# A change to a kernel

A Trainium2 kernel in raw Bass. Each change is traced through the code before it is run; then its result is given, and at the end why.

## The inputs

From the reference program:

~~~python
D_MODEL = 1024
BATCH = 1
SEQ = 512
DEPTH = 1
DEC_BATCH = 8
DEC_SEQ = 8
PAST_LEN = 4096
PAGE_SIZE = 128
HG_HEADS = 8
HG_DK = D_MODEL // HG_HEADS
HG_DV = HG_DK
HG_WIDTH = HG_HEADS * HG_DK
HG_CHUNK = 32
NSA_HEADS = 16
NSA_HD = D_MODEL // NSA_HEADS
NSA_KV_HEADS = 4
NSA_GROUP = NSA_HEADS // NSA_KV_HEADS
NSA_WIDTH = NSA_HEADS * NSA_HD
KV_WIDTH = NSA_KV_HEADS * NSA_HD
N_NSA_BRANCH = 3
CMP_BLOCK = 32
SEL_BLOCK = 64
SEL_TOPK = 8
WINDOW = 512
Q_BLOCK = 128
SEL_Q_BLOCK = 64
FORCE_BONUS = 1.0e4
ATT_SCALE = NSA_HD ** -0.5
N_BRANCH = 2
D_FF = 2816
CONV_W = 3
EPS = 1e-6
NEG = -1e30
IN_SPLITS = (HG_WIDTH,) * 4 + (NSA_WIDTH,) + (KV_WIDTH,) * 6 + (NSA_HEADS * N_NSA_BRANCH, N_BRANCH * D_MODEL)
IN_COLS = sum(IN_SPLITS)
IN_OFFSETS = [int(o) for o in np.cumsum(IN_SPLITS)[:-1]]
kernel_name = 'hybrid_hgrn2_nsa_convffn_step'
_drawn_inputs = setup_inputs
def setup_inputs(seed: int = 0) -> dict:
    key = jax.random.key(seed)
    ks = jax.random.split(key, 24)
    f32 = jnp.float32
    n_pages = PAST_LEN // PAGE_SIZE
    n_used = DEC_BATCH * n_pages
    n_pool = (5 * n_used + 3) // 4
    wb = min(WINDOW, PAST_LEN)
    nrm = lambda k, shape, s: jax.random.normal(k, shape, f32) * s
    page_table = jax.random.permutation(ks[0], n_pool)[:n_used].reshape(DEC_BATCH, n_pages).astype(jnp.int32)
    return {
        'x_prompt': nrm(ks[1], (BATCH, SEQ, D_MODEL), 1.0),
        'x_sample': nrm(ks[2], (DEC_BATCH, DEC_SEQ, D_MODEL), 1.0),
        'cache_cmp_kv': nrm(ks[3], (DEPTH, n_pool, PAGE_SIZE, 2, NSA_KV_HEADS, NSA_HD), 1.0),
        'cache_sel_kv': nrm(ks[4], (DEPTH, n_pool, PAGE_SIZE, 2, NSA_KV_HEADS, NSA_HD), 1.0),
        'page_table': page_table,
        'state_win_kv': nrm(ks[5], (DEPTH, DEC_BATCH, wb, 2, NSA_KV_HEADS, NSA_HD), 1.0),
        'state_hgrn': nrm(ks[6], (DEPTH, DEC_BATCH, HG_HEADS, HG_DK, HG_DV), 0.5),
        'state_conv': nrm(ks[7], (DEPTH, DEC_BATCH, CONV_W - 1, 2 * D_FF), 1.0),
        'w_in': nrm(ks[8], (DEPTH, D_MODEL, IN_COLS), D_MODEL ** -0.5),
        'hg_lb_logits': nrm(ks[9], (DEPTH + 1, HG_WIDTH), 0.1),
        'hg_norm_g': 1.0 + nrm(ks[10], (DEPTH, HG_DV), 0.05),
        'w_out': nrm(ks[11], (DEPTH, D_MODEL, D_MODEL), D_MODEL ** -0.5),
        'w_up': nrm(ks[12], (DEPTH, D_MODEL, 2 * D_FF), D_MODEL ** -0.5),
        'conv_w': nrm(ks[13], (DEPTH, CONV_W, 2 * D_FF), 0.5),
        'conv_b': nrm(ks[14], (DEPTH, 2 * D_FF), 0.01),
        'w_down': nrm(ks[15], (DEPTH, D_FF, D_MODEL), D_FF ** -0.5),
        'g_pre_mix': 1.0 + nrm(ks[16], (DEPTH, D_MODEL), 0.05),
        'g_post_mix': 1.0 + nrm(ks[17], (DEPTH, D_MODEL), 0.05),
        'g_pre_ffn': 1.0 + nrm(ks[18], (DEPTH, D_MODEL), 0.05),
        'g_post_ffn': 1.0 + nrm(ks[19], (DEPTH, D_MODEL), 0.05),
    }
def setup_inputs(seed=0):
    import zlib
    import numpy as np
    out = dict(_drawn_inputs(seed))
    spreads = {}
    factors = {'conv_b': 6.082}
    for name, (base, spread) in spreads.items():
        noise = np.random.default_rng([zlib.crc32(name.encode()), seed]).standard_normal(out[name].shape)
        drawn = base * np.exp(spread * noise) if base else spread * noise
        out[name] = __import__('jax').numpy.asarray(drawn.astype(out[name].dtype))
    for name, factor in factors.items():
        out[name] = (out[name] * factor).astype(out[name].dtype)
    return out
~~~

## The kernel

This version passes the check below. Parts that the changes do not touch are left out, as marked.

~~~python
import numpy as np
import concourse.bass as bass
from concourse import mybir
from contextlib import ExitStack
F32 = mybir.dt.float32
BF16 = mybir.dt.bfloat16
U32 = mybir.dt.uint32
I32 = mybir.dt.int32
ALU = mybir.AluOpType
ACT = mybir.ActivationFunctionType
AX = mybir.AxisListType
P = 128
D = 1024
T = 512
SB = 8
ST = 8
S = SB * ST
N = T + S
NHF = N // 2
KD = D // P
PT = T // P
TT = PT + 1
# ... lines 23 to 25 left out
NCH = T // CH
CPT = P // CH
NH, G, R, HD = 16, 4, 4, 64
KV = G * HD
BR = 3
CB = 32
PB = T // CB
# ... lines 33 to 49 left out
U_KT = U_KV + 15
# ... lines 51 to 58 left out
B_MG = B_NG + 1
B_WO = B_MG + 8
B_UP = B_WO + 4
B_DN = B_UP + NF
DN_T = [(0, 4), (4, 4), (8, 4), (12, 4), (16, 4), (20, 2)]
# ... lines 64 to 70 stand in the diff
def wait(eng, semaphore, value):
    if value > 0:
        eng.wait_ge(semaphore, value)
def build(nc, x_p, x_s, cache_c, cache_s, ptab, win_kv, st_hg, st_cv, w_in, lb_lg, hg_g, w_out, w_up,
          conv_w, conv_b, w_down, g_pm, g_qm, g_pf, g_qf,
          y_p, y_s, cmp_p, cmp_s, sel_p, sel_s, win_p, win_s, hgo_p, hgo_s, cv_p, cv_s):
    ctx = ExitStack()
    with ctx:
# ... lines 79 to 82 left out
        ident = sb("ident", [P, P])
# ... lines 84 to 88 left out
        hmask = sb("hmask", [P, P])
        hmask_s = sb("hmask_s", [S, S])
        scanm = sb("scanm", [P, N])
# ... lines 92 to 94 left out
        avm = sb("avm", [P, PT, R, CB])
# ... lines 96 to 130 left out
        def view(n, start=None):
            a = at[0] if start is None else start
            at[0] = a + n
            assert at[0] <= M, (at[0], M)
            return mem[:, a:a + n]
        hT = view(KD * N).rearrange("p (k n) -> p k n", n=N)
        a_ohg = at[0]
        ohg = view(KD * N).rearrange("p (k n) -> p k n", n=N)
# ... lines 139 to 149 left out
        qb, gb, eb, rb, fb, xb = [[view(N) for _ in range(2)] for _ in range(6)]
        vt = [view(TT * P).rearrange("p (i c) -> p i c", c=P) for _ in range(2)]
        vm = [view(CPT * P).rearrange("p (c v) -> p c v", v=P) for _ in range(PT)]
        vms = view(SB * P).rearrange("p (b v) -> p b v", v=P)
        att = view(T).rearrange("p (i t) -> p i t", t=P)
        att_s = view(S)
        ktok = view(T).rearrange("p (i t) -> p i t", t=P)
        ktok_s = view(P)
        dec = [view(NCH + SB) for _ in range(2)]
        st = view((NCH + 1) * P).rearrange("p (c v) -> p c v", v=P)
        s0s = [view(SB * P).rearrange("p (b v) -> p b v", v=P) for _ in range(2)]
        s1s = view(SB * P).rearrange("p (b v) -> p b v", v=P)
        at[0] = a_h
        xt = [view(D) for _ in range(TT)]
        xn = [view(D) for _ in range(2)]
# ... lines 165 to 168 left out
        onsa = view(KD * N).rearrange("p (k n) -> p k n", n=N)
        kT = view(4 * N).rearrange("p (b g n) -> p b g n", b=2, g=2)
        kcz = view(4 * PB).rearrange("p (g e c) -> p g e c", g=2, e=2)
        qbd = view(SB * 2 * S).rearrange("p (b g q) -> p b g q", b=SB, g=2)
# ... lines 173 to 175 left out
        nqT = view(KD * N).rearrange("p (k n) -> p k n", n=N)
        pr = [[view(T) for _ in range(2)] for _ in range(2)] + [[view(T), scanm[:, 0:T]]]
        pT = [[view(T).rearrange("p (j t) -> p j t", t=P) for _ in range(2)] for _ in range(2)]
        pcw = view(NH * PB).rearrange("p (h c) -> p h c", c=PB)
        pcm = view(NH * CB).rearrange("p (h c) -> p h c", c=CB)
        pcT = [view(T).rearrange("p (g t) -> p g t", t=P), avm.rearrange("p i r c -> p (i r c)").rearrange("p (g t) -> p g t", t=P)]
        at[0] = a_d
        SELW = NPG * P + S
        SCW = SELW + WIN + S
        sc = [view(SCW), None]
        nr = NSLOT * KD * WB // (PGC * KV)
# ... lines 187 to 193 stand in the diff
        osb = view(SB * HD).rearrange("p (b d) -> p b d", b=SB)
        kcs = view(2 * P).rearrange("p (g n) -> p g n", g=2)
# ... lines 196 to 202 stand in the diff
        a_x1 = a_kvt - SB * 2 * KV
        at[0] = a_x1
        x1 = view(TT * D).rearrange("p (i c) -> p i c", c=D)
        gqm, gqf = view(D), view(D)
        a_f = at[0]
        xr = [view(D) for _ in range(2)]
        hn = [view(D) for _ in range(2)]
        assert at[0] <= a_r
        at[0] = a_r + KD * N
        mgb = [view(N) for _ in range(2)]
        junk2 = view(D)
        wtail = view(D)
        mgb += [view(N) for _ in range(2)]
# ... lines 216 to 218 left out
        gT = view(NF * N).rearrange("p (j n) -> p j n", n=N)
        EXS = 2 + T
        EXT = EXS + SB * (ST + 2)
        ext = [[view(EXT) for _ in range(2)] for _ in range(2)]
        CVW = EXT - 2
        cva = [[view(EXT) for _ in range(2)] for _ in range(2)]
        sge = [view(EXT) for _ in range(2)]
        cog = [view(2 * (2 + 2 * SB)) for _ in range(2)]
# ... lines 227 to 232 left out
        s1w = [weights4(avm[:, :, :, :].rearrange("p i r c -> p (i r c)")), weights4(pnew[:, :, :].rearrange("p b q -> p (b q)"))]
        s2w = [weights4(scanm[:, 0:4 * P]), weights4(gqm[:, 0:4 * P])]
# ... lines 235 to 242 left out
        ps = ctx.enter_context(nc.psum_tensor("ps", [P, 8, 512], F32))
# ... lines 244 to 318 left out
        pg_k = [sem(f"pg_k{i}") for i in range(NKR)]
        pg_g = [sem(f"pg_g{i}") for i in range(NKR)]
        pg_v = [sem(f"pg_v{i}") for i in range(NVR)]
        ek_ok = sem("ek_ok")
        ekT_ok = sem("ekT_ok")
        es_ok = sem("es_ok")
        esc_ok = sem("esc_ok")
# ... lines 326 to 330 left out
        epT_ok = sem("epT_ok")
        epv_ok = sem("epv_ok")
# ... lines 333 to 342 left out
        c10_ok = sem("c10_ok")
# ... lines 344 to 445 left out
        def ext_n1(e):
            return e[:, 2 + NHF:2 + T], e[:, EXS:EXT].rearrange("p (b t) -> p b t", t=ST + 2)[:, :, 2:2 + ST]
# ... lines 448 to 452 left out
        cbank = ps[:, 7, :]
        obank = ps[:, 6, :]
        block = ctx.enter_context(nc.Block())
        STEPS = [(i, gp, r, br) for i in range(PT) for gp in range(2) for r in range(R) for br in range(2)]
# ... lines 457 to 461 left out
        def lands(ring, pages, window):
            n = []
            for kq in range(SB * (NPC + 1)):
                n.append((n[kq - ring] if kq >= ring else 0) + 16 * (pages if kq % (NPC + 1) < NPC else window))
            return n
        kland, gland = lands(NKR, PGC - len(K_POOL), 1), lands(NKR, len(K_POOL), 0)
        vland = lands(NVR, PGC, 1)
        def v_used(kq):
            bb, cc = divmod(kq - NVR, NPC + 1)
            return NC * bb + cc + 1
# ... lines 472 to 474 left out
        def _(sp):
            def weights(b):
                if b >= NSLOT:
                    sp.wait_ge(*block_used(b - NSLOT))
                for dst, src in wcols(b):
                    sp.dma_start(dst, src).then_inc(w_in_s[b % NSLOT], 16)
# ... lines 481 to 503 left out
            def e_load(kq, what, pages):
                b, c = divmod(kq, NPC + 1)
                ring, sems = ((kring, pg_k), (vring, pg_v))[what]
                slot, signal = ring[kq % len(ring)], sems[kq % len(ring)]
                if c == NPC:
                    sp.dma_start(slot, winr[b].rearrange("(j p) h c -> p j h c", p=P)[:, :, what, :]).then_inc(signal, 16)
                    return
                i = b * NPG + c * PGC + pages[0]
# ... lines 512 to 517 left out
            K_SP = [j for j in range(PGC) if j not in K_POOL]
# ... lines 519 to 521 left out
                e_load(kq, 0, K_SP)
            sp.wait_ge(pv_ok, NU)
            sp.wait_ge(qbd_ok, 1)
            for s in range(NC * SB + LAG):
                b, c = divmod(s + KAHEAD, NC)
# ... lines 527 to 533 stand in the diff
                    kq = b * (NPC + 1) + c
                    if kq >= NVR:
# ... lines 536 to 542 stand in the diff
            weights(B_MG + NKR // 2)
            sp.wait_ge(eo_ok, SB)
            sp.wait_ge(ons_ok, 1)
            sp.dma_start(gqm, g_qm.to_broadcast([P, D])).then_inc(par_in, 16)
            sp.dma_start(gqf, g_qf.to_broadcast([P, D])).then_inc(par_in, 16)
            sp.dma_start(cvi, st_cv.rearrange("l b w c -> (l b w) c")).then_inc(cvi_in, 16)
            for b in range(B_MG + NKR // 2 + 1, B_UP):
# ... lines 550 to 567 left out
        def _(pool):
# ... lines 569 to 573 left out
            for v, x in ((ident, 0.0), (ones, 1.0), (penf, 0.0), (hmask, 1.0), (hmask_s, 1.0), (scanm, 1.0),
# ... lines 575 to 582 left out
            sel(ident[:, :], [[-1, P]], 0, 1, 1.0, ALU.not_equal)
            sel(penf[:, :], [[-1, P]], 0, 1, NEG)
            sel(hmask[:, :], [[1, P]], 0, -1, 0.0)
            sel(hmask_s[:, :], [[1, S]], 0, -1, 0.0)
            c(g.memset(scanm[:, 0:T].rearrange("p (c t) -> p c t", t=CH)[:, :, 0:1], 0.0))
            c(g.memset(scanm[:, T:N].rearrange("p (c t) -> p c t", t=ST)[:, :, 0:1], 0.0))
# ... lines 589 to 594 left out
            sel(hmask[:, :].rearrange("p (c t) -> p c t", t=CH), [[-CH, CPT], [0, CH]], 0, 1, 0.0)
# ... lines 596 to 601 left out
            def gather(n):
                for _ in range(n):
# ... lines 604 to 606 left out
                    b, q = divmod(k, 8)
# ... lines 608 to 644 left out
            def e_gather(kq):
                b, c = divmod(kq, NPC + 1)
                for j in K_POOL:
                    i = b * NPG + c * PGC + j
                    pool.indirect_dma_start(kring[kq % NKR][:, j, :], None, pool_rows,
                                            bass.IndirectOffsetOnAxis(sidx[:, i:i + 1], 0)).then_inc(pg_g[kq % NKR], 16)
# ... lines 651 to 653 left out
            for m, (i, gp, r, br) in enumerate(STEPS):
# ... lines 655 to 657 left out
                g.tensor_scalar(v, v, ssm[:, m % 4, 1:2], gate[:, i, BR * h + 1 + br:BR * h + 2 + br], ALU.mult, ALU.mult)\
                    .then_inc(pn_ok[1], 1)
            pool.wait_ge(pv_ok, NU)
            pool.wait_ge(qbd_ok, 1)
            for s in range(NC * SB + LAG):
                b, c = divmod(s + KAHEAD, NC)
# ... lines 664 to 670 stand in the diff
                b = B_MG + q
                a11, a12, a21, a22 = wquads(b)
                pool.wait_ge(w_in_s[b % NSLOT], landed[b])
                if q >= 2:
# ... lines 675 to 700 left out
            for j in range(NF):
# ... lines 702 to 704 left out
                for a in range(2):
                    e, o = ext[j % 2][a], cog[j % 2][:, a * NCO:(a + 1) * NCO]
                    g.tensor_copy(o[:, 0:2], e[:, T:T + 2])
# ... lines 708 to 716 left out
        def _(act):
# ... lines 718 to 754 left out
            def h_v(h):
# ... lines 756 to 759 left out
                a.activation(vt[h % 2][0:S, PT, :], ps[0:S, b0 + 1, 0:P], ACT.Copy).then_inc(vt_ok, 1)
# ... lines 761 to 766 left out
            def h_ktok(h):
# ... lines 768 to 770 left out
                a.activation(ktok_s[0:S, :], ps[0:S, 6, 0:P], ACT.Copy).then_inc(ktok_ok, 1)
            def h_osq(h):
                act.wait_ge(o_ok, h + 1)
                a.activation(fb[h % 2][:, 0:T], ps[:, 7, :], ACT.Square)
                a.activation(fb[h % 2][:, T:N], ps[:, 6, 192:192 + S], ACT.Square).then_inc(osq_ok, 1)
# ... lines 776 to 830 left out
            for u in range(U_KT, U_CM):
                br, gp = divmod(u - U_KT, 2)
                unit(u)
                a.activation(kT[:, br, gp, 0:T], ps[:, 2 * (u % 2), :], ACT.Copy)
                a.activation(kT[:, br, gp, T:N], ps[:, 2 * (u % 2) + 1, 0:S], ACT.Copy).then_inc(kT_ok, 1)
            for u in range(U_NQ, U_NG):
                unit(u)
                a.activation(halves(nqT[:, u - U_NQ, :]), pu(u), ACT.Copy, scale=SCALE).then_inc(nq_ok, 1)
# ... lines 839 to 845 left out
            def c_evac(i):
# ... lines 847 to 849 left out
                a.activation(pcT[i % 2], ps[:, 7, :].rearrange("p (g t) -> p g t", t=P), ACT.Copy).then_inc(cpT_ok, 1)
            c_exp(0)
            for n in range(NU + TLAG):
# ... lines 853 to 861 left out
                if m >= 0:
# ... lines 863 to 867 left out
                    a.activation(pT[m % 2][0][:, 0:i + 1, :], ps[:, 4, 0:(i + 1) * P].rearrange("p (j t) -> p j t", t=P),
                                 ACT.Copy).then_inc(pT_ok[0], 1)
                if n % NQ == NQ - 3 and n < NU - 3:
                    c_exp(n // NQ + 1)
            def e_c2(b):
                act.wait_ge(c1_ok, b + 1)
                a.activation(kcs, cbank[:, 0:2 * P].rearrange("p (g n) -> p g n", g=2), ACT.Copy, scale=1.0 / CB).then_inc(c2_ok, 1)
            def e_c5(b):
                act.wait_ge(c4_ok, b + 1)
# ... lines 877 to 885 stand in the diff
                        act.wait_ge(enm_ok, b + 1)
                    for q, (o, n) in enumerate(PIECES[k]):
                        v = sc[b % 2][:, o:o + n]
                        ins = a.activation(v, v, ACT.Exp, bias=est[:, b % 2, 12 + (q > 0):13 + (q > 0)],
                                           accum_out=est[:, b % 2, 14 + k + (q > 0):15 + k + (q > 0)])
                if 4 in ks:
                    ins.then_inc(eex_ok, 1)
# ... lines 893 to 895 left out
            e_c2(0)
            e_c5(0)
            e_c7(0)
            for s in range(NC * SB + LAG):
# ... lines 900 to 930 stand in the diff
                wait(act, mg_v, 5 * (q - 1) + 2)
                a.activation(p1b, ps[:, 0, 0:NHF], ACT.Copy).then_inc(mg_a, 1)
                act.wait_ge(mp, 7 * q + 4)
                wait(act, u_hT, 2 * (q - 1))
# ... lines 935 to 938 left out
                a.activation(m0[:, NHF:N], m0[:, NHF:N], ACT.Sigmoid).then_inc(mge_ok, 1)
            a.preload_act_table_set("natural_log_exp_and_others")
            for i in range(TT):
# ... lines 942 to 947 left out
                else:
                    a.activation(wtail[0:S, 0:512], ps[0:S, 2 * w, :], ACT.Copy)
                    link(a.activation(wtail[0:S, 512:D], ps[64:64 + S, 2 * w, :], ACT.Copy))
# ... lines 951 to 956 left out
            for x in range(2):
                for y in range(2):
                    a.activation(ext[x][y][:, 0:2], ones[:, 0:2], ACT.Copy, scale=0.0)
            def f_out(j):
                act.wait_ge(cot_ok, j + 1)
                a.activation(cvo.rearrange("p (a c) -> p a c", a=2)[:, :, j * P:(j + 1) * P],
                             ps[0:NCO, 6 + j % 2, 0:2 * P].rearrange("p (a c) -> p a c", a=2), ACT.Copy).then_inc(cvo_ok, 1)
# ... lines 964 to 971 left out
            for j in range(NF):
# ... lines 973 to 975 left out
                for x in range(2):
                    es = ext[j % 2][x][:, EXS:EXT].rearrange("p (b t) -> p b t", t=ST + 2)
                    a.activation(es[:, :, 0:2], hist(j, x).rearrange("p (b w) -> p b w", w=2), ACT.Copy)
                act.wait_ge(pp, 7 * j + 1)
                a.activation(e0[:, 2:2 + NHF], ps[:, 0, 0:NHF], ACT.Copy).then_inc(up_a, 1)
# ... lines 981 to 984 left out
                a.activation(e0[:, 2:2 + NHF], ps[:, 0, 0:NHF], ACT.Copy).then_inc(up_a, 1)
# ... lines 986 to 995 left out
            for h in range(2):
                for i in range(TT):
                    n = TR[i]
                    bank = (TT * h + i) % 8
                    act.wait_ge(dn_ok, TT * h + i + 1)
                    wait(act, fo_ok, TT * h + i)
                    if i == PT:
                        rows = fo[0:n, i, :] if h == 0 else ftail[0:n]
                        a.activation(rows[:, 0:256], ps[0:n, bank, 0:256], ACT.Copy)
                        link(a.activation(rows[:, 256:512], ps[64:64 + n, bank, 0:256], ACT.Copy))
                        k = 0 if h == 0 else 3
                        a.activation(junk3[0:n, 0:512], rows, ACT.Square, accum_out=st_ss[0:n, k, i:i + 1]).then_inc(fo_ok, 1)
                    elif h == 0:
                        a.activation(junk3[0:n, 0:512], ps[0:n, bank, :], ACT.Square, accum_out=st_ss[0:n, 0, i:i + 1])
                        a.activation(fo[0:n, i, :], ps[0:n, bank, :], ACT.Copy).then_inc(fo_ok, 1)
                    else:
                        a.activation(junk3[0:n, 0:512], ps[0:n, bank, :], ACT.Square, accum_out=st_ss[0:n, 3, i:i + 1]).then_inc(fo_ok, 1)
# ... lines 1013 to 1016 left out
        def _(dve):
# ... lines 1018 to 1036 left out
            def tile_out(i, pairn, gcol, count):
                n = TR[i]
                dve.wait_ge(xtr_ok, count)
                src = ps[:, 2 * pairn:2 * pairn + 2, :].rearrange("p a (k n) -> p (a k) n", n=P)[:, :, 0:n]
# ... lines 1041 to 1200 left out
            for gp in range(2):
                for e in range(2):
                    for r in range(R):
                        src = nqT[64 * e:64 * e + 64, 4 * gp + r, T:N].rearrange("p (b t) -> p b t", t=ST)
# ... lines 1205 to 1228 left out
            def heads_out(m):
                i, gp, r, _ = STEPS[m]
# ... lines 1231 to 1238 left out
            for n in range(NU + VLAG + 1):
# ... lines 1240 to 1248 left out
                if 0 <= m < NU:
                    i, gp, r, br = STEPS[m]
# ... lines 1251 to 1254 left out
                    v.tensor_scalar(w, w, ssm[:, m % 4, 0:1], gv[:, i, 8 * gp + r, 1 + br:2 + br], ALU.mult, ALU.mult).then_inc(pn_ok[0], 1)
# ... lines 1256 to 1265 left out
            def e_c4(b):
                dve.wait_ge(c3_ok, b + 1)
                v.tensor_reduce(cst2[:, 0:1], cbank[:, 256:384], AX.X, ALU.max, negate=True).then_inc(c4_ok, 1)
            def e_c6(b):
                dve.wait_ge(c5_ok, b + 1)
                link(v.reciprocal(cst2[:, 2:3], cst2[:, 1:2]))
                link(v.tensor_scalar(psm, psm, cst2[:, 2:3], None, ALU.mult))
                wait(dve, c7_ok, b)
                v.tensor_scalar(psg, psm, gateq[:, b, 0:1], 1.0 / CB, ALU.mult, ALU.mult)
                pv2 = psm.rearrange("p (s c) -> p s c", c=2)
                v.tensor_tensor(pair, pv2[:, :, 0], pv2[:, :, 1], ALU.add).then_inc(c6_ok, 1)
            def e_c8(b):
                q = G * ST
                dve.wait_ge(c7_ok, b + 1)
                dve.wait_ge(c10_ok, b + 1)
                wait(dve, c9_ok, b)
                v.memset(imp[0:q, NSB:NSB + 1], BONUS)
                v.tensor_copy(imp[0:q, 1:NSB], cbank[0:q, 1:NSB])
                link(v.tensor_scalar(imp[0:q, 0:1], cbank[0:q, 0:1], BONUS, None, ALU.add))
# ... lines 1285 to 1288 left out
            def e_c10(b):
                dve.wait_ge(c9_ok, b + 1)
                v.tensor_copy(penq[b % 2], cbank[:, 64:64 + NSB + 1]).then_inc(pq_ok, 1)
                dve.wait_ge(pq_ok, b + 1)
            def e_scale(b, pieces):
                for k in pieces:
                    for q, (a, n) in enumerate(PIECES[k]):
                        x = sc[b % 2][:, a:a + n]
                        ins = v.tensor_scalar(x, x, est[:, b % 2, 20 + (q > 0):21 + (q > 0)], None, ALU.mult)
                    ins.then_inc(epn_ok, 1)
            def e_out(b):
                dve.wait_ge(epv_ok, NC * (b + 1))
                for g in range(G):
                    q = R * ST
                    ins = v.tensor_copy(osb[q * g:q * g + q, b, :], obank[q * g:q * g + q, HD * (g % 2):HD * (g % 2) + HD])
# ... lines 1304 to 1308 left out
            e_c4(0)
            e_c6(0)
            e_c8(0)
            e_c10(0)
            for s in range(NC * SB + LAG + 1):
                b, c = divmod(s, NC)
                w = sc[b % 2]
# ... lines 1316 to 1330 stand in the diff
                    dve.wait_ge(es_ok, s + 1)
                    if b >= 2:
                        dve.wait_ge(et_ok, s - 2 * NC + 1)
                    dve.wait_ge(v_dn, n_v[0])
                    bank = ps[:, 2 + s % 2, :]
                    if c < NPC:
                        link(v.tensor_tensor(w[:, c * 512:(c + 1) * 512].rearrange("p (s k) -> p s k", k=SELB),
                                             bank.rearrange("p (s k) -> p s k", k=SELB),
                                             penq[b % 2][:, 8 * c:8 * c + 8].unsqueeze(2).to_broadcast([P, 8, SELB]), ALU.add))
                        v.tensor_reduce(x[:, c:c + 1], w[:, c * 512:(c + 1) * 512], AX.X, ALU.max).then_inc(esc_ok, 1)
                    elif c == NPC:
                        v.tensor_tensor(w[:, SELW:SELW + ST], bank[:, 0:ST], pen8[:, 1, :], ALU.add)
                        link(v.tensor_copy(w[:, SELW + ST:SELW + WIN], bank[:, ST:WIN]))
                        v.tensor_reduce(x[:, 10:11], w[:, SELW:SELW + WIN], AX.X, ALU.max).then_inc(esc_ok, 1)
                    else:
                        mark(v.tensor_tensor(w[:, NPG * P:SELW], bank[:, 0:S], pnew[:, b, :], ALU.add))
                        link(v.tensor_tensor(w[:, SELW + WIN:SCW], bank[:, S:2 * S], pnew[:, b, :], ALU.add))
                        mark(v.tensor_reduce(x[:, 8:9], w[:, NPG * P:SELW], AX.X, ALU.max))
                        v.tensor_reduce(x[:, 11:12], w[:, SELW + WIN:SCW], AX.X, ALU.max).then_inc(esc_ok, 1)
# ... lines 1350 to 1356 stand in the diff
                    link(v.reciprocal(y[:, 20:21], y[:, 20:21]))
# ... lines 1358 to 1373 stand in the diff
                v.tensor_copy(onsa[:, :, T:N].rearrange("p k (b t) -> p b k t", t=ST),
                              cbank.rearrange("p (b k t) -> p b k t", k=KD, t=ST)).then_inc(ons_ok, 1)
            def merged(q, x):
                n, m = 2 * q + 1 - x, mgb[2 * (q % 2) + x]
# ... lines 1378 to 1389 left out
            for q in range(KD):
                m0, m1 = mgb[2 * (q % 2):2 * (q % 2) + 2]
                p6, p5, p4 = [ps[:, i, 0:NHF] for i in (1, 2, 3)]
                u2, u3, c22 = m0[:, NHF:N], m1[:, 0:NHF], m1[:, NHF:N]
# ... lines 1394 to 1436 left out
            def gated(j):
# ... lines 1438 to 1441 left out
                v.tensor_tensor(gT[:, j, 0:T], s[:, 0:T], cva[j % 2][1][:, 0:T], ALU.mult)
                s3, b3 = [y[:, EXS:EXT].rearrange("p (b t) -> p b t", t=ST + 2)[:, :, 0:ST] for y in (s, cva[j % 2][1])]
                v.tensor_tensor(gT[:, j, T:N].rearrange("p (b t) -> p b t", t=ST), s3, b3, ALU.mult).then_inc(g_ok, 1)
# ... lines 1445 to 1487 left out
            for i in range(TT):
# ... lines 1489 to 1492 left out
                for h in range(2):
                    src = fo[0:n, i, :] if h == 0 else ps[0:n, (TT + i) % 8, :] if i < PT else ftail[0:n]
# ... lines 1495 to 1502 left out
        def _(pe):
# ... lines 1504 to 1566 left out
            t.transpose(ps[:, 4, 0:33], prow[:, :], ident[0:33, 0:33]).then_inc(econst, 1)
# ... lines 1568 to 1584 left out
            def h_keys(h):
# ... lines 1586 to 1590 left out
                t.transpose(ps[0:S, 6, 0:P], e[:, T:N], ident[:, :]).then_inc(ktr_ok, 1)
                for i in range(PT):
                    t.matmul(ps[:, 5, i * P:(i + 1) * P], e[:, i * P:(i + 1) * P], x[:, i * P:(i + 1) * P], start=True, stop=True)
                t.matmul(ps[0:S, 6, 128:128 + S], e[:, T:N], x[:, T:N], start=True, stop=True).then_inc(at_ok, 1)
# ... lines 1595 to 1672 left out
            for u in range(U_KT, U_CM):
                br, gp = divmod(u - U_KT, 2)
# ... lines 1675 to 1713 left out
            def c_transposes(i):
                pe.wait_ge(cpr_ok, i + 1)
                for g in range(G):
                    mm = t.transpose(ps[:, 7, g * P:(g + 1) * P], pcm[:, g * R:(g + 1) * R, :].rearrange("p r c -> p (r c)"), ident[:, :])
                mm.then_inc(cpt_ok, 1)
            def values(m):
                i, gp, r, br = STEPS[m]
                outs = [(e, 2 * gp + e, ps[64 * e:64 * e + 64, 6, 0:P]) for e in range(2)]
                if br == 0:
                    pe.wait_ge(cpT_ok, i + 1)
                    wait(pe, on_ok, m // 2)
                    for _, g, out in outs:
# ... lines 1726 to 1728 left out
                for j in range(i + 1):
                    for e, g, out in outs:
                        c0 = (C_VS, C_VW)[br] + g * HD
                        mm = t.matmul(out, kvt[:, j, c0:c0 + HD], pT[m % 2][e][:, j, :], start=False,
                                      stop=(br == 1 and j == i), skip_group_check=True)
                mm.then_inc(pv_ok, 1)
            def masked_scores(n):
                i, gp, r, br = STEPS[n]
# ... lines 1737 to 1741 left out
                for e in range(2):
                    mm = t.matmul(ps[:, b + e, 0:w], nqT[64 * e:64 * e + 64, 4 * gp + r, i * P:w], kT[64 * e:64 * e + 64, br, gp, 0:w],
# ... lines 1744 to 1750 left out
            for n in range(NU + VLAG):
# ... lines 1752 to 1754 left out
                if 0 <= m < NU:
# ... lines 1756 to 1758 left out
                    for e in range(2):
                        pe.wait_ge(pn_ok[e], m + 1)
                        wait(pe, pT_ok[e], m)
                        for j in range(i + 1):
                            mm = t.transpose(ps[:, 4 + e, j * P:(j + 1) * P], pr[m % 3][e][:, j * P:(j + 1) * P], ident[:, :])
# ... lines 1764 to 1768 left out
            def e_c1(b):
                wait(pe, pq_ok, b)
                for gp in range(2):
                    mm = t.transpose(cbank[:, gp * P:(gp + 1) * P], cmt[:, b, gp * P:(gp + 1) * P], ident[:, :])
                mm.then_inc(c1_ok, 1)
            def e_c3(b):
                pe.wait_ge(c2_ok, b + 1)
                for gp in range(2):
                    mm = t.matmul(cbank[64 * gp:64 * gp + 64, 256:384], qbd[:, b, gp, :], kcs[:, gp, :], start=True, stop=True)
                mm.then_inc(c3_ok, 1)
            def e_c7(b):
                pe.wait_ge(c6_ok, b + 1)
                t.transpose(cbank[:, 384:512], psg, ident[:, :])
                t.matmul(cbank[0:G * ST, 0:NSB], rmat[:, :], pair, start=True, stop=True).then_inc(c7_ok, 1)
            def e_c9(b):
                pe.wait_ge(c8_ok, b + 1)
                t.matmul(cbank[:, 64:64 + NSB + 1], rmatT[:, :], pen32[0:G * ST, :], start=True, stop=True).then_inc(c9_ok, 1)
            def e_values(m):
                bb, cc = divmod(m, NC)
                if cc == 0:
                    wait(pe, eo_ok, bb)
# ... lines 1790 to 1796 stand in the diff
                    vq = bb * (NPC + 1) + cc
                    pe.wait_ge(pg_v[vq % NVR], vland[vq])
                if cc <= NPC:
                    parts = [(j, gp, vring[vq % NVR][:, j, gp * P:(gp + 1) * P]) for j in range(PGC) for gp in range(2)]
                else:
                    parts = [(br, gp, kvt[0:S, PT, (C_VS, C_VW)[br] + gp * P:(C_VS, C_VW)[br] + (gp + 1) * P])
                             for br in range(2) for gp in range(2)]
                rows_in = P if cc <= NPC else S
                for j, gp, values in parts:
# ... lines 1806 to 1811 stand in the diff
            e_c3(0)
            e_c7(0)
            e_c9(0)
            pe.wait_ge(p_ok, NU)
            for s in range(NC * SB + LAG):
                b, c = divmod(s, NC)
                m = s - LAG
                bb, cc = divmod(m, NC)
                keys = b < SB and c <= NPC
                kq = b * (NPC + 1) + c
# ... lines 1822 to 1861 stand in the diff
                    if c == 8:
                        e_c9(b + 1)
            e_values(NC * SB - 1)
            def swap():
                pe.wait_ge(eo_ok, SB)
                heads = ident[:, :].rearrange("p (k e t) -> p k e t", e=2, t=ST)
# ... lines 1868 to 1870 left out
                mm.then_inc(sw_ok, 1)
            def product(bank, lhs, rhs, first, count):
                for k in range(KD // 2):
                    mm = t.matmul(ps[:, bank, 0:NHF], lhs[:, k, :], rhs[:, k, :], start=(first and k == 0),
# ... lines 1875 to 1881 stand in the diff
                a11, a12, s3m, a22 = wquads(B_MG + q)
                wait(pe, mg_a, 2 * q)
                product(0, a11, b11, True, mp)
                pe.wait_ge(ms_ok, 4 * q + 2)
# ... lines 1886 to 1905 left out
            def cin():
                pe.wait_ge(cvi_in, 16)
                pe.wait_ge(hT_ok, TT + PT - 1)
                for j in range(NF):
                    for x in range(2):
                        mm = t.transpose(hist(j, x), cvi[:, x * FF + j * P:x * FF + (j + 1) * P], ident[0:2 * SB, 0:2 * SB])
# ... lines 1912 to 1939 left out
            def cot(j):
                pe.wait_ge(cog_ok, j + 1)
                wait(pe, cvo_ok, j - 1)
                for x in range(2):
                    mm = t.transpose(ps[0:NCO, 6 + j % 2, x * P:(x + 1) * P], cog[j % 2][:, x * NCO:(x + 1) * NCO], ident[:, :])
# ... lines 1945 to 1974 left out
            for h in range(2):
                if h == 1:
                    pe.wait_ge(cvo_ok, NF)
                for q, (k0, nk) in enumerate(DN_T):
# ... lines 1979 to 1984 left out
                    for k, i in steps:
# ... lines 1986 to 1988 left out
                        bank = (TT * h + i) % 8
# ... lines 1990 to 2006 left out
def kernel(**inputs):
# ... lines 2008 to 2011 left out
    for name in _INS:
        a = np.ascontiguousarray(inputs[name])
        arrays[f"in_{name}"] = a
        args.append(nc.dram_tensor(f"in_{name}", a.shape, mybir.dt.from_np(a.dtype), kind="ExternalInput").ap())
    for i, shape in enumerate(_OUTS):
        args.append(nc.dram_tensor(f"out_{i}", shape, F32, kind="ExternalOutput").ap())
# ... lines 2018 to 2020 left out
~~~

## The check

Each version is built for the chip and then run in the instruction-level simulator with its race detector on. The run must end, and the outputs must be finite and agree with the reference within bounds. A version can fail by a data race, a semaphore race, a deadlock, NaN or inf, wrong values, a read of memory that it has not written, or a refusal by the build. The simulator fills memory that was never written with NaN and refuses most reads of bytes that still belong to an earlier tile.

## Change 1, to the kernel above

~~~diff
--- before.py
+++ after.py
@@ -64,7 +64,7 @@
 PGC = 4
 NPC = NPG // PGC
 NC = NPC + 2
-LAG = NC + 6
+LAG = NC + 7
 K_POOL = (0, 1, 2)
 KAHEAD, VAHEAD = 4, 3
 NKR, NVR = 6, 5
@@ -187,7 +187,9 @@
         ering = [wring[:, s * PGC * KV:(s + 1) * PGC * KV].rearrange("p (g c) -> p g c", c=KV)
                  for s in [(B_MG % NSLOT * (nr // NSLOT) + i) % nr for i in range(nr)]]
         ering += [view(PGC * KV).rearrange("p (g c) -> p g c", c=KV) for _ in range(NKR + NVR - len(ering))]
-        kTs = [view(2 * PGC * P).rearrange("p (g n) -> p g n", g=2) for _ in range(2)]
+        kTs = [[view(PGC * P) for _ in range(2)] for _ in range(2)]
+        kTs.append([avm[:, :, :, :].rearrange("p i r c -> p (i r c)"), scanm[:, 0:PGC * P]])
+        KB = (0, 1, 5)
         pTs = [view(PGC * P).rearrange("p (j q) -> p j q", q=P)]
         kring, vring = ering[0:NKR], ering[NKR:]
         sc[1] = view(SCW, a_kvt)
@@ -196,7 +198,7 @@
         pTs.append(view(PGC * P).rearrange("p (j q) -> p j q", q=P))
         assert at[0] <= a_kvt + PT * 6 * KV
         at[0] = a_vcz
-        psm, psg, pscT = view(P), view(P), [view(P) for _ in range(2)]
+        psm, psg, pscT = view(P), view(P), [view(P) for _ in range(2)] + [hmask[:, :]]
         pair, imp, imr, pen32 = view(NSB), view(NSB + 1), view(NSB + 1), view(NSB + 1)
         penq = [view(NSB + 1) for _ in range(2)]
         assert at[0] <= a_d
@@ -527,7 +529,7 @@
                 if b < SB and c <= NPC:
                     kq = b * (NPC + 1) + c
                     if kq >= KAHEAD:
-                        wait(sp, ek_ok, kq - NKR + 1)
+                        wait(sp, ek_ok, 2 * (kq - NKR + 1))
                         e_load(kq, 0, K_SP)
                 b, c = divmod(s + VAHEAD - LAG, NC)
                 if 0 <= b < SB and c <= NPC:
@@ -536,7 +538,7 @@
                         sp.wait_ge(epv_ok, v_used(kq))
                     e_load(kq, 1, list(range(PGC)))
                 if s == NC * SB:
-                    sp.wait_ge(ek_ok, SB * (NPC + 1))
+                    sp.wait_ge(ek_ok, 2 * SB * (NPC + 1))
                     for b in range(B_MG, B_MG + NKR // 2):
                         weights(b)
             sp.wait_ge(epv_ok, NC * SB)
@@ -664,7 +666,7 @@
                 if b < SB and c < NPC:
                     kq = b * (NPC + 1) + c
                     if kq >= KAHEAD:
-                        wait(pool, ek_ok, kq - NKR + 1)
+                        wait(pool, ek_ok, 2 * (kq - NKR + 1))
                         e_gather(kq)
             pool.wait_ge(es_ok, NC * SB)
             for q in range(KD):
@@ -877,9 +879,9 @@
                 a.activation(psm, cbank[:, 256:384], ACT.Exp, bias=cst2[:, 0:1], accum_out=cst2[:, 1:2]).then_inc(c5_ok, 1)
             def e_c7(b):
                 act.wait_ge(c7_ok, b + 1)
-                if b >= 2:
-                    act.wait_ge(epv_ok, NC * (b - 2) + 1)
-                a.activation(pscT[b % 2], cbank[:, 384:512], ACT.Copy).then_inc(c10_ok, 1)
+                if b >= 3:
+                    act.wait_ge(epv_ok, NC * (b - 3) + 1)
+                a.activation(pscT[b % 3], cbank[:, 384:512], ACT.Copy).then_inc(c10_ok, 1)
             def e_exp(b, ks):
                 for k in ks:
                     if k == 0:
@@ -900,31 +902,32 @@
                 b, c = divmod(s, NC)
                 if b < SB and c <= NPC:
                     kq = b * (NPC + 1) + c
-                    act.wait_ge(ek_ok, kq + 1)
-                    if kq >= 2:
-                        bb, cc = divmod(kq - 2, NPC + 1)
+                    if kq >= 3:
+                        bb, cc = divmod(kq - 3, NPC + 1)
                         act.wait_ge(es_ok, NC * bb + cc + 1)
-                    a.activation(kTs[kq % 2], ps[:, 0:2, :], ACT.Copy).then_inc(ekT_ok, 1)
+                    for gp in range(2):
+                        act.wait_ge(ek_ok, 2 * kq + gp + 1)
+                        a.activation(kTs[kq % 3][gp], ps[:, KB[(2 * kq + gp) % 3], :], ACT.Copy).then_inc(ekT_ok, 1)
                 m = s - LAG
                 if m >= 0:
                     bb, cc = divmod(m, NC)
                     act.wait_ge(et_ok, m + 1)
                     wait(act, epv_ok, m - 1)
-                    src = ps[:, 4 + m % 2, :].rearrange("p (j q) -> p j q", q=P)
+                    src = ps[:, 4, :].rearrange("p (j q) -> p j q", q=P)
                     if cc < NC - 1:
                         ins = a.activation(pTs[m % 2], src, ACT.Copy)
                     else:
                         ins = a.activation(pTs[m % 2][0:S, 0:2, :], src[0:S, 0:2, :], ACT.Copy)
                     ins.then_inc(epT_ok, 1)
                 if b + 1 < SB:
-                    if c == 3:
+                    if c == 1:
                         e_c2(b + 1)
-                    if c == 5:
+                    if c == 4:
                         e_c5(b + 1)
                     if c == 7:
                         e_c7(b + 1)
-                if c < 4 and 0 < b <= SB:
-                    e_exp(b - 1, [c] if c < 3 else [3, 4])
+                if 1 <= c < 5 and 0 < b <= SB:
+                    e_exp(b - 1, [c - 1] if c < 4 else [3, 4])
             for q in range(KD):
                 m0, m1 = mgb[2 * (q % 2):2 * (q % 2) + 2]
                 act.wait_ge(mp, 7 * q + 1)
@@ -1316,15 +1319,15 @@
                 m = s - LAG - 1
                 if m >= 0 and m % NC == NC - 1:
                     e_out(m // NC)
-                if s == NC * SB + 7:
+                if s == NC * SB + 8:
                     dve.wait_ge(et_ok, NC * (SB - 1))
                     link(v.tensor_tensor(mtw[0], b12, b11, ALU.subtract))
-                if s == NC * SB + 8:
+                if s == NC * SB + 9:
                     v.tensor_tensor(mtw[1], b22, mtw[0], ALU.subtract).then_inc(mt_ok, 1)
-                if s == NC * SB + 9:
+                if s == NC * SB + 10:
                     v.tensor_tensor(mtw[2], b22, b12, ALU.subtract)
                     dve.wait_ge(mt_ok, 1)
-                if s == NC * SB + 10:
+                if s == NC * SB + 11:
                     v.tensor_tensor(mtw[3], b21, mtw[1], ALU.subtract).then_inc(mt_ok, 1)
                 if b < SB:
                     x = est[:, b % 2, :]
@@ -1350,7 +1353,7 @@
                         dve.wait_ge(esc_ok, s + 1)
                         v.tensor_reduce(x[:, 12:13], x[:, 0:9], AX.X, ALU.max, negate=True)
                         v.tensor_reduce(x[:, 13:14], x[:, 10:12], AX.X, ALU.max, negate=True).then_inc(enm_ok, 1)
-                if c == 4 and 0 < b <= SB:
+                if c == 5 and 0 < b <= SB:
                     y = est[:, (b - 1) % 2, :]
                     dve.wait_ge(eex_ok, b)
                     link(v.tensor_reduce(y[:, 20:21], y[:, 14:19], AX.X, ALU.add))
@@ -1358,16 +1361,16 @@
                     link(v.reciprocal(y[:, 21:22], y[:, 19:20]))
                     v.tensor_tensor(y[:, 20:22], y[:, 20:22], gateq[:, b - 1, 1:3], ALU.mult).then_inc(ecf_ok, 1)
                     dve.wait_ge(ecf_ok, b)
-                if 4 <= c < 7 and 0 < b <= SB:
-                    e_scale(b - 1, ([0, 1], [2, 3], [4])[c - 4])
+                if 5 <= c < 8 and 0 < b <= SB:
+                    e_scale(b - 1, ([0, 1], [2, 3], [4])[c - 5])
                 if b + 1 < SB:
+                    if c == 2:
+                        e_c4(b + 1)
                     if c == 4:
-                        e_c4(b + 1)
-                    if c == 5:
                         e_c6(b + 1)
-                    if c == 7:
+                    if c == 6:
                         e_c8(b + 1)
-                    if c == 9:
+                    if c == 8:
                         e_c10(b + 1)
             def swapped():
                 dve.wait_ge(sw_ok, 1)
@@ -1790,7 +1793,7 @@
                     pe.wait_ge(c10_ok, bb + 1)
                     t.matmul(obank[:, 0:P], identb[:, :], zerob[:, :], start=True, stop=False, skip_group_check=True)
                     for gp in range(2):
-                        t.matmul(obank[gp * S:(gp + 1) * S, 0:P], pscT[bb % 2][:, gp * S:(gp + 1) * S],
+                        t.matmul(obank[gp * S:(gp + 1) * S, 0:P], pscT[bb % 3][:, gp * S:(gp + 1) * S],
                                  cmt[:, bb, KV + gp * P:KV + (gp + 1) * P], start=False, stop=False, skip_group_check=True)
                 pe.wait_ge(epT_ok, m + 1)
                 if cc <= NPC:
@@ -1806,6 +1809,19 @@
                     mm = t.matmul(obank[gp * S:(gp + 1) * S, 0:P], pTs[m % 2][0:rows_in, j, gp * S:(gp + 1) * S], values,
                                   start=False, stop=(cc == NC - 1 and j == 1), skip_group_check=True)
                 mm.then_inc(epv_ok, 1)
+            def scores(n):
+                b, c = divmod(n, NC)
+                kq = b * (NPC + 1) + c
+                wait(pe, esc_ok, n - 1)
+                for gp in range(2):
+                    out = ps[64 * gp:64 * gp + 64, 2 + n % 2, :]
+                    if c <= NPC:
+                        pe.wait_ge(ekT_ok, 2 * kq + gp + 1)
+                        mm = t.matmul(out, qbd[:, b, gp, :], kTs[kq % 3][gp], start=True, stop=True)
+                    else:
+                        for br in range(2):
+                            mm = t.matmul(out[:, br * S:(br + 1) * S], qbd[:, b, gp, :], kT[:, br, gp, T:N], start=True, stop=True)
+                mm.then_inc(es_ok, 1)
             pe.wait_ge(on_ok, PT * NH // 2)
             pe.wait_ge(qbd_ok, 1)
             e_c1(0)
@@ -1822,40 +1838,31 @@
                 if keys:
                     pe.wait_ge(pg_k[kq % NKR], kland[kq])
                     pe.wait_ge(pg_g[kq % NKR], gland[kq])
-                    wait(pe, ekT_ok, kq)
                     for gp in range(2):
+                        wait(pe, ekT_ok, 2 * kq + gp - 2)
+                        bank = KB[(2 * kq + gp) % 3]
                         for j in range(PGC):
-                            mm = t.transpose(ps[:, gp, j * P:(j + 1) * P], kring[kq % NKR][:, j, gp * P:(gp + 1) * P], ident[:, :])
-                    mm.then_inc(ek_ok, 1)
+                            mm = t.transpose(ps[:, bank, j * P:(j + 1) * P], kring[kq % NKR][:, j, gp * P:(gp + 1) * P], ident[:, :])
+                        mm.then_inc(ek_ok, 1)
                 if m >= 0:
                     pe.wait_ge(epn_ok, NP * bb + min(cc // 2, NP - 1) + 1)
-                    wait(pe, epT_ok, m - 1)
+                    wait(pe, epT_ok, m)
                     if cc < NC - 1:
                         o = cc * 512 if cc < NPC else SELW
                         for j in range(PGC):
-                            mm = t.transpose(ps[:, 4 + m % 2, j * P:(j + 1) * P], sc[bb % 2][:, o + j * P:o + (j + 1) * P], ident[:, :])
+                            mm = t.transpose(ps[:, 4, j * P:(j + 1) * P], sc[bb % 2][:, o + j * P:o + (j + 1) * P], ident[:, :])
                     else:
                         for j, o in enumerate((NPG * P, SELW + WIN)):
-                            mm = t.transpose(ps[0:S, 4 + m % 2, j * P:(j + 1) * P], sc[bb % 2][:, o:o + S], ident[:, :])
+                            mm = t.transpose(ps[0:S, 4, j * P:(j + 1) * P], sc[bb % 2][:, o:o + S], ident[:, :])
                     mm.then_inc(et_ok, 1)
                 if m >= 1:
                     e_values(m - 1)
-                if b < SB:
-                    wait(pe, esc_ok, s - 1)
-                    for gp in range(2):
-                        out = ps[64 * gp:64 * gp + 64, 2 + s % 2, :]
-                        if keys:
-                            if gp == 0:
-                                pe.wait_ge(ekT_ok, kq + 1)
-                            mm = t.matmul(out, qbd[:, b, gp, :], kTs[kq % 2][:, gp, :], start=True, stop=True)
-                        else:
-                            for br in range(2):
-                                mm = t.matmul(out[:, br * S:(br + 1) * S], qbd[:, b, gp, :], kT[:, br, gp, T:N], start=True, stop=True)
-                    mm.then_inc(es_ok, 1)
+                if 0 < s <= NC * SB:
+                    scores(s - 1)
                 if b + 1 < SB:
-                    if c == 3:
+                    if c == 1:
                         e_c1(b + 1)
-                    if c == 4:
+                    if c == 2:
                         e_c3(b + 1)
                     if c == 6:
                         e_c7(b + 1)
@@ -1875,7 +1882,7 @@
                                   stop=(k == KD // 2 - 1), skip_group_check=True)
                 mm.then_inc(count, 1)
             b11, b12, b21, b22 = hquads()
-            pe.wait_ge(ekT_ok, SB * (NPC + 1))
+            pe.wait_ge(ekT_ok, 2 * SB * (NPC + 1))
             pe.wait_ge(esc_ok, NC * SB)
             for q in range(KD):
                 weights(B_MG + q)
~~~

### Trace

1. The hunks, in order.
- `LAG` goes from `NC + 6` to `NC + 7`.
- `kTs` gets three slots, the third in `avm` and `scanm`. `KB = (0, 1, 5)` names the key banks.
- `pscT` gets a third slot, `hmask`.
- SP and Pool waits on `ek_ok` are doubled.
- ACT `e_c7` indexes by `b % 3`.
- ACT copies keys per `gp` and reads probabilities from bank 4 only. `e_c2` moves to c=1, `e_c5` to c=4, `e_exp` to c=1..4, and `e_c7` stays at c=7.
- DVE `mtw` steps and softmax steps move one later. `e_c4`, `e_c6`, `e_c8`, `e_c10` move to c=2, 4, 6, 8.
- PE reads `pscT[bb % 3]`. `scores(s - 1)` replaces the in-step scores. `e_c1` moves to c=1 and `e_c3` to c=2, while `e_c7` (c=6) and `e_c9` (c=8) stay. The final `ekT_ok` wait is doubled.

2. Constants. PAST_LEN/PAGE_SIZE gives NPG=32, so NPC=8, NC=10, LAG=17. There are 72 key chunks, and the loops run s=0..96 (DVE to 97). `e_exp` and `e_scale` use five pieces, taken as NP=5.

3. Does the compress chain close on itself? Take b=0, building batch 1.
- PE s=1, `e_c1(1)`: waits `pq_ok >= 1`, met by the prologue `e_c10(0)`. ACT s=1 then runs `e_c2`.
- PE s=2 runs `e_c3`, DVE s=2 `e_c4`, ACT s=4 `e_c5`, DVE s=4 `e_c6`, PE s=6 `e_c7`.
- ACT s=7, `e_c7(1)`: gives `c10_ok` = 2.
- DVE s=6, `e_c8(1)`: `dve.wait_ge(c10_ok, b + 1)` needs 2. DVE stands at the end of step 6 until ACT ends step 7.

What ACT needs up to that point:
- For kq=7: `es_ok >= 5` (kq−3=4) and `ek_ok >= 15, 16`, from the PE transposes at the start of step 7.
- PE reaches them after step 6: `scores(5)` needs `esc_ok >= 4`, and `e_c7(1)` needs `c6_ok >= 2`.
- DVE gave both by its step 4.
- The transposes wait `ekT_ok >= 12, 13`, given by ACT step 6 or earlier.
No cycle forms in batch 0.

4. The same point with m ≥ 0. At s=17 (b=1, c=7, m=0), DVE stands in step 16 `e_c8(2)` for ACT step 17.
- ACT step 17 first waits `et_ok >= 1`.
- PE step 17 gives it after `epn_ok >= NP*0 + 0 + 1 = 1`.
- DVE step 15 (c=5) runs `e_scale(0, [0, 1])`, giving `epn_ok` = 2 before it stands.
- In general, c=7 gives m = 10(b−1), so cc=0 and the wait is 5(b−1)+1, met at DVE step 10b+5.
- `wait(act, epv_ok, m - 1)` at s=27 needs 9. That is `e_values(8)` in PE step 26.
- PE step 26 has m=9, needing `epn_ok >= 5` (DVE step 17), and `scores(25)` needs `esc_ok >= 24` (DVE step 23).
All of these precede DVE's stop in step 26.

5. `e_values` at cc=0. In PE step 28, `e_values(10)` waits `eo_ok >= 1`.
- DVE runs `e_out(0)` where s−18=9, at the start of step 27, needing `epv_ok >= 10`.
- PE step 27 gives that through `e_values(9)`, needing only `epT_ok >= 10` from ACT step 26.
- DVE enters step 27 after ACT step 27, which needs `et_ok >= 11`, given earlier in PE step 27.
- ACT `e_c7(3)` in step 27 needs `epv_ok >= 1`, long met.
The chain is open. DVE step 8's `e_c10` waits `c9_ok` from PE step 8, which waits `c8_ok` from DVE step 6; its increment line is left out.

6. Softmax chain. DVE step 9 waits `es_ok >= 10`, from `scores(9)` in PE step 10, and then gives `enm_ok` = 1.
- ACT waits for `enm_ok` in step 11 (k=0). PE step 10 needs `ekT_ok >= 17` for kq=9, from ACT step 8, so nothing circles back.
- `eex_ok` comes at ACT step 14 and DVE takes it at step 15.
- `epn_ok`: m=2 (s=19) needs 2, and m=8 (s=25) needs 5, given at DVE step 17.
- Reuse of `sc`: DVE step 20 waits `et_ok >= 1` (PE step 17), and step 29 waits 10 (PE step 26). Both lie behind.

7. Key banks. Let u = 2kq+gp, with bank `KB[u % 3]`.
- The previous use of the bank is u−3, whose copy brings `ekT_ok` to u−2, which is what `wait(pe, ekT_ok, 2 * kq + gp - 2)` asks.
- For u=3 (bank 0) the wait is 1. For u=143 (bank 5) it is 141.
- ACT waits `ek_ok >= u + 1`.
- First use of bank 5 is u=2, with no `ekT_ok` wait. The prompt phase used banks 4+e for the `pT` transposes. `values` lines showing the `pT_ok` wait are left out, but PE stands behind `pe.wait_ge(on_ok, PT * NH // 2)`, and those copies feed the `values` matmuls issued earlier.
- SP, kq=6: `ek_ok >= 2` covers both halves of chunk 0. The total is 144.

8. `kTs` slots. ACT at kq=3 overwrites slot 0 after `es_ok >= 1`. At kq=12 it waits `10*1+0+1 = 11`, the count of `scores(10)`, which read kq=9. That is produced in PE step 11, while kq=12 is step 13. Each `[P, 512]` view matches one bank, and `avm` holds 4·R·CB = 512 columns.

Is the first write to slot 2 ordered after prompt use?
- `avm` doubles as `pcT[1]` and `scanm` as `pr[2][1]`.
- Both are read by PE matmuls or transposes issued before the key transposes. The Trainium skill, TensorE page, states that matmuls complete in program order, so `ek_ok >= 5` follows them.
- DVE's reads of `scanm` as a mask sit in left-out lines.
- `s1w[0]` and `s2w[0]` alias these buffers later. Pool waits `es_ok >= NC * SB` first, and chunk 71 (slot 2) is read by `scores(78)`, count 79.

9. Bank 4 single. PE at m waits `epT_ok >= m`, the copy of m−1. ACT waits `et_ok >= m + 1`. `pTs[m % 2]` still waits `epv_ok >= m − 1`. Closed by those three lines.

10. Score banks. `scores(n)` waits `esc_ok >= n − 1`, DVE's finish of n−2 on the same bank. For n=79, c=9, the branch uses `kT` only.

11. `pscT` slot 2 is `hmask`, first written by `e_c7(2)` at s=17 and read at `e_values(20)`. Slot 0 is rewritten by `e_c7(3)` after `epv_ok >= 1`, which follows the read at m=0.

12. Bank 7 with moved steps. The Trainium skill, PSUM page, warns that two engines on one bank and quadrant collide, reads included.
- `e_c1(b+1)` waits `pq_ok`, which follows `e_c10`, `e_c9`, `e_c8` and `c10_ok`.
- Each later link waits on its predecessor: c1→c2→c3→c4→c5→c6→c7→c10→c8.
- `penq[(b+1) % 2]` is written at c=8 of batch b, and its readers in batch b−1 lie ten steps back on DVE.

13. Tail. The `mtw` steps at s=88..91 wait `et_ok >= 70`, given at PE step 86 (m=69). All four fall within 0..97. PE ends at m=79 followed by `e_values(79)`. SP's V load for kq waits on `e_values` of kq−5, issued VAHEAD before use, and shifts with `LAG`.

14. Weighing. No wait cycle and no miscounted semaphore was found. The riskiest new access is ACT's write of `kTs[2]` into `avm` and `scanm`. It is closed against PE readers by `act.wait_ge(ek_ok, 2 * kq + gp + 1)`, and against DVE by the prologue's `on_ok` wait. The tightest wait is `e_c8` at c=6, shown open in steps 3 and 4. The forecast is a pass, with a race in left-out lines as the remaining risk.

Verdict before the run: it passes the check (chance of passing: 72 in 100).

### Result

The version passed the check. It also gave the right result on a Trainium2 chip.

## Why change 1 passed

A near version deadlocked:

~~~text
DeadlockException: Deadlock detected!
simulate(): machine quiescent with 6 timeline(s) still parked — deadlock:
  Core 0: PE waits for DVE, DVE waits for ACT, ACT waits for PE.
  Core 0: PE is stuck at I-14684 (EventSemaphore, just before kernel.py:1794): eo_ok (Sem215) is 0 and must be >= 1. DVE I-9151 (TensorCopy, kernel.py:1306) would add 1, but comes 11 instructions after I-9135, where DVE is stuck; 7 more instructions would add to it.
  Core 0: DVE is stuck at I-9135 (EventSemaphore, just before kernel.py:1285): c10_ok (Sem225) is 3 and must be >= 4. ACT I-6014 (Activation, kernel.py:884) would add 1, but ACT is stuck at it; 4 more instructions would add to it.
[cut]
~~~

From that version to this one:

~~~diff
--- before.py
+++ after.py
@@ -199,5 +199,5 @@
         assert at[0] <= a_kvt + PT * 6 * KV
         at[0] = a_vcz
-        psm, psg, pscT = view(P), view(P), [view(P) for _ in range(2)]
+        psm, psg, pscT = view(P), view(P), [view(P) for _ in range(2)] + [hmask[:, :]]
         pair, imp, imr, pen32 = view(NSB), view(NSB + 1), view(NSB + 1), view(NSB + 1)
         penq = [view(NSB + 1) for _ in range(2)]
@@ -880,7 +880,7 @@
             def e_c7(b):
                 act.wait_ge(c7_ok, b + 1)
-                if b >= 2:
-                    act.wait_ge(epv_ok, NC * (b - 2) + 1)
-                a.activation(pscT[b % 2], cbank[:, 384:512], ACT.Copy).then_inc(c10_ok, 1)
+                if b >= 3:
+                    act.wait_ge(epv_ok, NC * (b - 3) + 1)
+                a.activation(pscT[b % 3], cbank[:, 384:512], ACT.Copy).then_inc(c10_ok, 1)
             def e_exp(b, ks):
                 for k in ks:
@@ -1794,5 +1794,5 @@
                     t.matmul(obank[:, 0:P], identb[:, :], zerob[:, :], start=True, stop=False, skip_group_check=True)
                     for gp in range(2):
-                        t.matmul(obank[gp * S:(gp + 1) * S, 0:P], pscT[bb % 2][:, gp * S:(gp + 1) * S],
+                        t.matmul(obank[gp * S:(gp + 1) * S, 0:P], pscT[bb % 3][:, gp * S:(gp + 1) * S],
                                  cmt[:, bb, KV + gp * P:KV + (gp + 1) * P], start=False, stop=False, skip_group_check=True)
                 pe.wait_ge(epT_ok, m + 1)
~~~

With `LAG = NC + 7` = 17, the compress chain runs far ahead of the value matmuls, and `pscT` is the buffer that carries a batch across that gap. The rule comes from the code: ACT's slot-reuse wait in `e_c7` must name an `epv_ok` count that PE reaches without DVE leaving `e_c8`.

In the near version `e_c7(3)`, at ACT step 27, waited `epv_ok >= NC * (b - 2) + 1` = 11. That count comes from `e_values(10)` in PE step 28, which opens with `wait(pe, eo_ok, bb)`, needing 1. DVE gives `eo_ok` in `e_out(0)` at step 27, but stands in step 26 at `dve.wait_ge(c10_ok, b + 1)`, needing 4. This is the message: PE at I-14684 with `eo_ok` 0, DVE at I-9135 with `c10_ok` 3, ACT stuck at I-6014.

The third slot, `hmask[:, :]`, turns the wait into `NC * (b - 3) + 1` = 1, met by `e_values(0)` in PE step 18. It still protects the slot, since `pscT[0]` is read at cc=0 of batch 0. The kernel before the change kept two slots safely because `LAG` was 16 and `e_c8` ran at c=7, so `e_c8(3)` stood in DVE step 27, after `e_out(0)` at the start of DVE step 26. The cycle consists of semaphore waits alone, so the near version would hang on a chip too (not run).

The trace in hindsight. The forecast was right. Step 5 decided it: it followed `eo_ok`, `c10_ok` and `e_c7(3)` needing only `epv_ok >= 1`, without noting that two slots would need 11.

Two statements are false, and neither touches the verdict. Step 4 says that ACT step 17 first waits `et_ok >= 1`; the key copies of kq=16 come before it, waiting `es_ok >= 15` and `ek_ok >= 33, 34`. Step 12 puts the readers of `penq[(b+1) % 2]` ten steps back; the last one, at c=7 of batch b−1, lies eleven steps before the write at c=8 of batch b.

Steps 2 (NP=5), 5 (`c8_ok`), 7 (first use of bank 5) and 8 (DVE reads of `scanm`) rested on left-out lines. Step 11 named no ordering against earlier `hmask` readers. The race detector's pass and the chip run settle these for the runs made.

To carry over. When a hand-scheduled pipeline's lag grows or a step moves earlier, recompute for each slot-reuse wait the loop step that produces its count, and check that this producer does not stand behind an engine that is waiting for the slot's writer.
